# A change to a kernel

A Trainium2 kernel in raw Bass. Each change is traced through the code before it is run; then its result is given, and at the end why.

## The inputs

From the reference program:

~~~python
D_MODEL = 1024
BATCH = 1
SEQ = 512
DEPTH = 1
CHUNK = 64
N_MIXERS = 3
N_LAYERS_A = len(range(0, DEPTH, N_MIXERS))
N_LAYERS_B = len(range(1, DEPTH, N_MIXERS))
N_LAYERS_C = len(range(2, DEPTH, N_MIXERS))
RMS_EPS = 1e-6
D_FF = 4 * D_MODEL
CONV_W = 4
GDN_DK = 128
GDN_DV = 128
GDN_HEADS = D_MODEL // GDN_DK
GDN_QK = GDN_HEADS * GDN_DK
GDN_V = GDN_HEADS * GDN_DV
GDN_CONV_CH = 2 * GDN_QK + GDN_V
GDN_IN = GDN_CONV_CH + GDN_V + 2 * GDN_HEADS
S5_GROUP = 16
S5_GROUPS = D_MODEL // S5_GROUP
S5_STATE = 64
M2_INNER = 2 * D_MODEL
M2_HEAD_DIM = 64
M2_HEADS = M2_INNER // M2_HEAD_DIM
M2_GROUPS = 8
M2_HPG = M2_HEADS // M2_GROUPS
M2_STATE = 128
M2_BC = M2_GROUPS * M2_STATE
M2_CONV_CH = M2_INNER + 2 * M2_BC
M2_IN = M2_INNER + M2_CONV_CH + M2_HEADS
HEAD_DIM = 64
CONV_HEADS = 4
ATTN_HEADS = 8
SGU_HEADS = 4
CONV_W_2 = CONV_HEADS * HEAD_DIM
ATTN_W = ATTN_HEADS * HEAD_DIM
SGU_W = SGU_HEADS * HEAD_DIM
D_MIX = CONV_W_2 + ATTN_W + SGU_W
CONV_WIDTH = 3
def setup_inputs(seed=0):
    out = dict(first_inputs(seed))
    for name, value in second_inputs(seed + 1).items():
        if name != "x":
            out[name + "_2"] = value
    return out
def setup_inputs(seed=0):
    import zlib
    import numpy as np
    out = dict(_drawn_inputs(seed))
    spreads = {}
    factors = {'norm_mlp_g': 2.73,
     'gdn_o_norm_g': 3.709,
     'q_norm_g_2': 5.472,
     'k_norm_g_2': 7.43,
     'sgu_norm_g_2': 6.456,
     'sgu_b_2': 4.743,
     'norm3_g_2': 35.703}
    for name, (base, spread) in spreads.items():
        noise = np.random.default_rng([zlib.crc32(name.encode()), seed]).standard_normal(out[name].shape)
        drawn = base * np.exp(spread * noise) if base else spread * noise
        out[name] = __import__('jax').numpy.asarray(drawn.astype(out[name].dtype))
    for name, factor in factors.items():
        out[name] = (out[name] * factor).astype(out[name].dtype)
    return out
~~~

## The kernel

This version passes the check below. Parts that the changes do not touch are left out, as marked.

~~~python
from contextlib import ExitStack
import numpy as np
import concourse.bass as bass
from concourse import mybir
ACT = mybir.ActivationFunctionType
ALU = mybir.AluOpType
F32 = mybir.dt.float32
F32R = mybir.dt.float32r
P = 128
T = 512
D = 1024
KT = D // P
H = 8
C = T // P
# ... lines 15 to 17 left out
PAIRS = 4
TAPS = 4
HD = 64
TAPS2 = 3
LN_EXP = "natural_log_exp_and_others"
NEG = -1e30
# ... lines 24 to 36 left out
                      ("sgu_g", 2), ("a_log", 8), ("dt_b", 8)):
    PC[_name] = (_n, _n + _width)
    _n += _width
NPAR = _n
# ... lines 41 to 47 stand in the diff
            const, reg, per = const + reg * per, 0, 0
        assert per % 4 == 0
        self.const, self.reg, self.per = const, reg, per
    def plus(self, n):
# ... lines 52 to 58 left out
def build(nc, a, out):
    ctx = ExitStack()
    with ctx:
        def sb(name, shape, dt=F32):
            return ctx.enter_context(nc.sbuf_tensor(name, shape, dt))
        def bank(name):
            return ctx.enter_context(nc.psum_tensor(name, [P, T], F32))
        def sem(name):
            return ctx.enter_context(nc.semaphore(name))
        h = sb("h", [P, KT, T])
        xh, xl = sb("xh", [P, KT, T], F32R), sb("xl", [P, KT, T], F32R)
        yh, yl = sb("yh", [P, KT, T], F32R), sb("yl", [P, KT, T], F32R)
# ... lines 71 to 73 left out
        cst = sb("cst", [P, CST])
        keep = sb("kept", [P, 3 * P])
        par = sb("par", [P, NPAR + KT + 1])
        xpad = sb("xpad", [P, T + 4])
        work = sb("work", [P, 29 * T])
        ident, ones, tri = keep[:, 0:P], keep[:, P:2 * P], keep[:, 2 * P:3 * P]
        def W(n, m=1):
            return work[:, n * T:(n + m) * T]
        def ch(ap, c):
            return ap[:, c * P:(c + 1) * P]
# ... lines 84 to 108 left out
        Ti, TT, Xs, kb, kd, vb = W(16), W(17), W(18), W(19), W(20), W(21)
        nw, qd, vn, eg, osq, yb = W(22), W(23), W(24), W(25), W(26), W(27)
        S = W(28)[:, 0:P]
        tabs = W(28)[:, 128:288]
        tab5 = tabs.rearrange("p (x h) -> p x h", h=H)
        tcur = W(28)[:, 288:308]
        cwc = W(28)[:, 308:320]
        small = W(28)[:, 320:512]
# ... lines 117 to 119 left out
        ps = [bank(f"ps{n}") for n in range(6)]
        proj = nc.dram_tensor("proj", (P, KT, T), F32, kind="Internal").ap()
# ... lines 122 to 148 left out
        tt0_d, id_d = sem("tt_pairs"), sem("tt_identity")
        x_sq = sem("x_square_sums")
        s_keep = sem("kept_in")
        y_free = sem("yh_read")
# ... lines 153 to 161 stand in the diff
                                             sem("qk2_normed"))
        cv, y_hi, y_lo = sem("conv2_steps"), sem("y2_hi"), sem("y2_lo")
        gelu_d, sg_sq, sg_sum, sg_ln, sg_rs, sg_n, sg_tr, sg_w, sg_mm, sg_b, sg_y = (
            sem("gelu_done"), sem("sgu_squared"), sem("sgu_sums"), sem("sgu_ln"), sem("sgu_rstd"), sem("sgu_normed"),
            sem("sgu_transposed"), sem("sgu_masked"), sem("sgu_mm"), sem("sgu_biased"), sem("sgu_y"))
        p_in, p_hi, p_lo, ple_mm, ple_cp = sem("p_in"), sem("p_hi"), sem("p_lo"), sem("ple_tiles"), sem("ple_copied")
        pp_out, pp_in = [sem("proj_out0"), sem("proj_out1")], sem("proj_in")
        gate_s, gate_p, h_final = sem("gate_sigmoid"), sem("gated"), sem("h_final")
# ... lines 170 to 177 stand in the diff
        ph, pl = yh[:, 0:2, :], yl[:, 0:2, :]
        praw = W(12, 2).rearrange("p (k t) -> p k t", k=2)
        stage = [W(8, 4), W(12, 4)]
        pp = W(4, 8)
        pp3 = pp.rearrange("p (k t) -> p k t", t=T)
        gz = [W(14), W(15)]
        vtok, sgy = [W(12), W(13)], [W(14), W(15)]
        sg_cp = [sem("sgu_v_copied0"), sem("sgu_v_copied1")]
        def zps(n, kb, at, w):
# ... lines 187 to 197 stand in the diff
        def load_unit(sp, n, b):
            if not isinstance(n, int) or n >= 2:
                sp.wait_ge(lo_done, n - 1)
            sp.dma_start(raw[b][:].unsqueeze(1), a["weights"][:, bass.ds(n, 1), :]).then_inc(w_in[b], 16)
# ... lines 202 to 211 left out
        def split_hi(act, u):
# ... lines 213 to 215 left out
            nc.scalar.activation(slot(u)[0][:], raw[u.const % 2][:], ACT.Copy).then_inc(hi_done, 1)
        def split_lo(dve, u):
# ... lines 218 to 220 left out
            hi, lo = slot(u)
            nc.vector.tensor_tensor(lo[:], raw[u.const % 2][:], hi[:].bitcast(F32), ALU.subtract).then_inc(lo_done, 1)
# ... lines 223 to 226 left out
        def unit_steps(pe, u, mh, ml, gate=None, order=range(KT), freed=None):
            b, (whi, wlo), dst = u.const % 2, slot(u), accumulator(u)
            pe.wait_ge(lo_done, u.number(1))
            if not u.known_below(2) and dst is acc[b]:
                beside = u.per == 0 and u.const in (U_OUT1 + 6, U_OUT1 + 7)
                pe.wait_ge(evac[b], u.half(-2 if beside else 0))
            for n, k in enumerate(order):
                if gate is not None:
                    gate(k)
                hi, lo = ch(whi, k), ch(wlo, k)
# ... lines 237 to 248 left out
        def _(sp):
# ... lines 250 to 256 left out
            sp.dma_start(W(21)[:, 0:P], a["w_ab"]).then_inc(s_wab, 16)
            load_unit(sp, 1, 1)
            sp.dma_start(cst[:, 0:6 * HD], a["levels"]).then_inc(s_cst, 16)
            load_units(sp, 2, U_OUT1 + 4)
            sp.wait_ge(xs_d, H * 6)
            sp.dma_start(cst[:], a["cst2"]).then_inc(s_cst, 16)
# ... lines 263 to 275 left out
        def pe_gate_steps(pe):
            def mm():
                pe.wait_ge(g_dve, 1)
                for k in range(KT):
                    hi, lo = wh[3][:, k * 16:(k + 1) * 16], wl[3][:, k * 16:(k + 1) * 16]
# ... lines 281 to 293 left out
            def row():
                pe.wait_ge(g_dve, 8)
                nc.tensor.transpose(ps[4][0:64, 0:P], tabs[:, 0:64], ident).then_inc(g_pe, 1)
# ... lines 297 to 317 left out
        def pe_head_steps(pe, i, project):
            b = i - 1
            past = not isinstance(i, int) or i > 1
# ... lines 321 to 406 left out
            def os(c):
                def step():
# ... lines 409 to 412 left out
                    if c < C - 1:
                        nc.tensor.matmul(ps[4][:, 0:P], ch(kd, c), ch(vn, c), start=True, stop=True).then_inc(su_d, 1)
# ... lines 415 to 453 left out
        def pe_gdn(pe, i, head, project, out_steps=None):
# ... lines 455 to 490 left out
            if project:
                for _ in todo:
                    pass
        def pe_mlp(pe, base, g, x0, first, freed=None):
# ... lines 495 to 503 left out
            for n in range(KT):
# ... lines 505 to 509 left out
                run_unit(pe, u, yh, yl, gate, freed=freed if n == KT - 1 else None)
        def hid_count(base, g):
            return (0 if base == U_FF1 else FF_GROUPS * KT) + g * KT
        def rstd_mm(pe, sums):
            pe.wait_ge(accs_t, sums)
            nc.tensor.matmul(ps[0][:], ones, accb, start=True, stop=True).then_inc(rs_mm, 1)
        accb, rstd = W(27), W(28)
        yl_done = sem("hidden_split")
        hid_sq, hid_h = sem("hidden_squared"), sem("hidden_hi")
        def pe_pair_steps(pe, i):
            b = i - 1
            past = not isinstance(i, int) or i > 1
            def vtok():
# ... lines 523 to 525 left out
                for c in range(C):
                    last = nc.tensor.transpose(ch(ps[5], c), ch(vr, c), ident)
                last.then_inc(vt_mm, 1)
            def scores():
                pe.wait_ge(qk_n, i * 2)
# ... lines 531 to 561 stand in the diff
                pe.wait_ge(vt_d, i)
                if past:
                    pe.wait_ge(al_d, b)
                for kb, (_, _, at) in enumerate(ZAT):
                    for n in range(2):
# ... lines 567 to 573 stand in the diff
                pe.wait_ge(qk_ln, i * 2)
                pe.wait_ge(vt_d, i)
            nc.tensor.matmul(ps[n][:], blk, (qs, ks)[n], start=True, stop=True).then_inc(qk_sum, 1)
        def pe_proj(pe, n):
# ... lines 578 to 583 left out
            for m in range(4):
                for k in range(2):
                    hi, lo = ch(wh[u % 4], k * 4 + m), ch(wl[u % 4], k * 4 + m)
                    nc.tensor.matmul(ps[2 + m][:], hi, ph[:, k, :], start=(k == 0), stop=False)
# ... lines 588 to 595 stand in the diff
                pe.wait_ge(s_cst, 32)
                def gate(k):
                    pe.wait_ge(xl_done, 2 * KT + k + 1)
                pe_proj(pe, 0)
# ... lines 600 to 610 left out
                pe.wait_ge(tri_d, 2)
# ... lines 612 to 616 left out
            for at, step in enumerate(pe_pair_steps(pe, i)):
                step()
                for _ in range(ATT_FILL[at]):
                    next(todo)
                    done += 1
                    if normed and done in QK_AT:
                        pe_qk_sum(pe, i, QK_AT.index(done))
            for _ in todo:
                pass
        def pe_conv_sgu(pe):
            for t in range(2):
                pe.wait_ge(sg_sq, t + 1)
                nc.tensor.matmul(ps[5 - t][:], blk, (qs, ks)[t], start=True, stop=True).then_inc(sg_sum, 1)
            run_unit(pe, Unit(U_CONV + 4), xh, xl)
            for t in range(2):
                pe.wait_ge(sg_n, t + 1)
                for c in range(C):
                    last = nc.tensor.transpose(ch(ps[t], c), ch((qn, kn)[t], c), ident)
# ... lines 635 to 638 left out
            pe.wait_ge(al_d, PAIRS)
# ... lines 640 to 650 left out
        def mixed_gate(k):
            if k < 2:
                nc.tensor.wait_ge(y_lo, (1, 4)[k])
            elif k == 2:
                nc.tensor.wait_ge(al_d, PAIRS)
# ... lines 656 to 665 left out
        def _(pe):
# ... lines 667 to 699 left out
        def act_rstd(act, n, src, dst, scale):
            act.wait_ge(rs_mm, n)
            nc.scalar.activation(dst, src, ACT.Ln, scale=scale, bias=EPS).then_inc(lnd, 1)
            act.wait_ge(lnd, n)
            nc.scalar.activation(dst, dst, ACT.Exp, scale=-0.5).then_inc(rst, 1)
        def act_gate_steps(act):
            def s1():
                act.wait_ge(g_dve, 4)
                nc.scalar.activation(small[:, 64:96], small[:, 0:32], ACT.Abs).then_inc(g_act, 1)
                act.wait_ge(g_act, 2)
                nc.scalar.activation(small[:, 64:96], small[:, 64:96], ACT.Exp, scale=-1.0).then_inc(g_act, 1)
                act.wait_ge(g_act, 3)
                nc.scalar.activation(small[:, 64:96], small[:, 64:96], ACT.Ln, bias=1.0).then_inc(g_act, 1)
                nc.scalar.activation(small[:, 128:160], small[:, 32:64], ACT.Exp, scale=-1.0).then_inc(g_act, 1)
                nc.scalar.activation(small[:, 160:168], par[:, PC["a_log"][0]:PC["a_log"][1]], ACT.Exp).then_inc(g_act, 1)
            def s2():
                act.wait_ge(g_dve, 8)
                nc.scalar.activation(tabs[:, 64:96], tabs[:, 0:32], ACT.Exp).then_inc(g_act, 1)
                nc.scalar.activation(tabs[:, 96:160], tabs[:, 96:160], ACT.Exp).then_inc(g_act, 1)
            def s3():
                act.wait_ge(g_dve, 10)
                act.dma_start(rows.rearrange("s c h t -> (s c h) t"), W(23)[0:64, 0:P]).then_inc(g_dma, 16)
# ... lines 722 to 729 left out
        def act_decay(act, h):
# ... lines 731 to 738 left out
            nc.scalar.activation(dec, dec, ACT.Exp, scale=-1.0).then_inc(dec_d, 1)
        def act_knorm(act, h):
# ... lines 741 to 743 left out
            nc.scalar.activation(sqk, kap, ACT.Ln).then_inc(lnk_d, 1)
            act.wait_ge(lnk_d, h + 1)
            nc.scalar.activation(sqk, sqk, ACT.Exp, scale=0.5).then_inc(sk_d, 1)
        def act_onorm(act, i):
            act.wait_ge(oss_d, i)
            nc.scalar.activation(osq, ps[4][:], ACT.Ln, scale=1.0 / P, bias=EPS * EPS * P).then_inc(oln, 1)
            act.wait_ge(oln, i)
            nc.scalar.activation(osq, osq, ACT.Exp, scale=-0.5).then_inc(ors, 1)
        def act_gdn(act, i, head, project):
            b = i - 1
            past = not isinstance(i, int) or i > 1
            def xcopy():
                act.wait_ge(x_d, b * 6 + 6)
                act.wait_ge(tx_d, b * 6 + 5)
                nc.scalar.activation(Xs[HD:, 0:C * HD], ps[0][HD:, 0:C * HD], ACT.Copy).then_inc(xs_d, 1)
            def first_tap(n):
# ... lines 760 to 770 left out
                nc.scalar.activation(buf, xpad[:, 3:3 + T], ACT.Copy, scale=cwc[:, tap:tap + 1]).then_inc(tap3_d, 1)
            def vn_copy(c):
# ... lines 773 to 775 left out
                nc.scalar.activation(ch(vn, c), ch(ps[3], c), ACT.Copy, scale=rhoc[:, c:c + 1]).then_inc(vn_d, 1)
# ... lines 777 to 779 left out
            if not head:
# ... lines 781 to 797 left out
                nc.scalar.activation(eg, grow, ACT.Exp).then_inc(eg_d, 1)
# ... lines 799 to 821 left out
            nc.scalar.activation(sq, qc, ACT.Square, scale=EPS ** 0.5 * P).then_inc(qsq_d, 1)
# ... lines 823 to 850 left out
            if project:
                act.wait_ge(qd_d, i)
                nc.scalar.activation(eg, grow, ACT.Exp).then_inc(eg_d, 1)
# ... lines 854 to 876 left out
        def act_yh(act, i):
            act.wait_ge(yb_d, i)
            nc.scalar.activation(yh[:, bass.ds(i - 1, 1), :], yb.unsqueeze(1), ACT.Copy).then_inc(yh_d, 1)
        def act_nw(act, i):
# ... lines 881 to 883 left out
            nc.scalar.activation(nw[:, P:], ps[1][:, P:], ACT.Copy, scale=-1.0).then_inc(nw_d, 1)
# ... lines 885 to 890 left out
        def act_norm_tile(act, m, b, half, gname):
# ... lines 892 to 894 left out
            nc.scalar.activation(xh[:, m, :], h[:, m, :], ACT.Copy, scale=pc(gname, m)).then_inc(xh_done, 1)
            if n > KT:
                act.wait_ge(accs_t, n - KT)
            nc.scalar.activation(W(26), h[:, m, :], ACT.Square).then_inc(sqs, 1)
            if gname == "fn_g":
                if m > 0:
                    act.wait_ge(sums2, m)
                nc.scalar.activation(sq2, h[:, m, :], ACT.Square, scale=pc("fin_g", m)).then_inc(sqs2, 1)
        def act_mlp(act, base, g, first, last, gname):
            for n in range(KT):
# ... lines 905 to 914 left out
                nc.scalar.activation(yh[:, n, :], hs, ACT.Copy).then_inc(hid_h, 1)
            for n in range(KT):
# ... lines 917 to 919 left out
                if last and base == U_FF1 and n == KT - 1:
                    act.wait_ge(p_in, 16)
                    act.wait_ge(y_free, 1)
                    nc.scalar.activation(ph, praw, ACT.Copy).then_inc(p_hi, 1)
                if last:
                    act_norm_tile(act, n, u.const % 2, u.half(1), gname)
        hr, hs = W(24), W(25)
        def act_rsqrt(act, buf, src, scale, summed, summed_n, ln_sem, rs_sem, n):
            act.wait_ge(summed, summed_n)
            nc.scalar.activation(buf, src, ACT.Ln, scale=scale, bias=EPS).then_inc(ln_sem, 1)
            act.wait_ge(ln_sem, n)
            nc.scalar.activation(buf, buf, ACT.Exp, scale=-0.5).then_inc(rs_sem, 1)
        def act_proj(act, n):
# ... lines 933 to 936 left out
            for m in range(4):
# ... lines 938 to 941 left out
                nc.scalar.activation(ch5(stage[n], m), ps[2 + m][:], ACT.Copy).then_inc(ple_cp if m < 3 else evac[u % 2], 1)
            act.wait_ge(ple_cp, 3 * n + 3)
            act.wait_ge(evac[u % 2], u // 2 + 1)
            act.dma_start(proj[:, 4 * n:4 * n + 4, :], stage[n].rearrange("p (k t) -> p k t", t=T)).then_inc(pp_out[n], 16)
        def act_att(act, i, head, project):
            b = i - 1
            past = not isinstance(i, int) or i > 1
            normed = not (isinstance(i, int) and i == PAIRS)
            def hi(n):
# ... lines 951 to 977 stand in the diff
                act.wait_ge(evac[u.const % 2], u.half(1))
                if head:
                    act.wait_ge(qk_n, i * 2)
                nc.scalar.activation((qs, ks)[n], (qr, kr)[n], ACT.Square).then_inc(qk_sq, 1)
            def rsqrt(n):
                act_rsqrt(act, (qs, ks)[n], ps[n][:], 1.0 / HD, qk_sum, i * 2 + n + 1, qk_ln, qk_rs, i * 2 + n + 1)
            if not head:
# ... lines 985 to 987 left out
                hi(0)
                act_rsqrt(act, r1, r1, 1.0 / D, scale_d, 2, ln2, rs2, 2)
                hi(1)
                square(0)
                square(1)
                hi(2)
                rsqrt(0)
                rsqrt(1)
# ... lines 996 to 1003 stand in the diff
            if past:
# ... lines 1005 to 1018 stand in the diff
            if normed:
                rsqrt(1)
        def act_conv_sgu(act):
# ... lines 1022 to 1030 left out
            for t in range(2):
                act_rsqrt(act, (qs, ks)[t], ps[5 - t][:], 1.0 / HD, sg_sum, t + 1, sg_ln, sg_rs, t + 1)
            act.wait_ge(cv, 5)
            nc.scalar.activation(yh[:, 0, :], qr, ACT.Copy).then_inc(y_hi, 1)
            act.wait_ge(sg_tr, 1)
            nc.scalar.activation(vtok[0], ps[0][:], ACT.Copy).then_inc(sg_cp[0], 1)
            split_hi(act, Unit(U_CONV + 7))
            for t in range(2):
                act.wait_ge(sg_y, t + 1)
                nc.scalar.activation(yh[:, 6 + t, :], sgy[t], ACT.Copy).then_inc(y_hi, 1)
            act.wait_ge(cv, 10)
            nc.scalar.activation(yh[:, 1, :], kr, ACT.Copy).then_inc(y_hi, 1)
# ... lines 1043 to 1051 left out
        def _(act):
# ... lines 1053 to 1055 left out
            for k in range(KT):
                if k % 2 == 0:
                    act.wait_ge(s_x[k // 2], 16)
                nc.scalar.activation(xh[:, k, :], h[:, k, :], ACT.Copy, scale=pc("mix_g", k)).then_inc(xh_done, 1)
            act.wait_ge(s_wab, 16)
            nc.scalar.activation(wh[3][:, 0:P], W(21)[:, 0:P], ACT.Copy).then_inc(g_act, 1)
            split_hi(act, Unit(1))
            for k in range(KT):
                nc.scalar.activation(W(11 + k), h[:, k, :], ACT.Square).then_inc(sqs, 1)
# ... lines 1065 to 1095 left out
        def dve_gate_steps(dve):
            def s1():
                dve.wait_ge(g_pe, 1)
                nc.vector.tensor_tensor(W(22)[0:16, :], ps[1][0:16, :], xrstd[0:16, :], ALU.mult).then_inc(g_dve, 1)
            def s2a():
# ... lines 1101 to 1103 left out
                nc.vector.tensor_tensor(small[:, 0:32].rearrange("p (c h) -> p c h", c=C), src[:, 0], dtb,
                                        ALU.add).then_inc(g_dve, 1)
                nc.vector.tensor_copy(small[:, 32:64].rearrange("p (c h) -> p c h", c=C), src[:, 1]).then_inc(g_dve, 1)
            def s2b():
                dve.wait_ge(g_act, 6)
                nc.vector.scalar_tensor_tensor(out=small[:, 64:96], in0=small[:, 0:32], scalar=0.0, in1=small[:, 64:96],
                                               op0=ALU.max, op1=ALU.add).then_inc(g_sp, 1)
# ... lines 1111 to 1115 left out
                nc.vector.tensor_scalar(small[:, 128:160], small[:, 128:160], 1.0, None, ALU.add).then_inc(g_sp, 1)
                dve.wait_ge(g_sp, 2)
                nc.vector.reciprocal(tabs[:, 32:64], small[:, 128:160]).then_inc(g_dve, 1)
            def s2c():
# ... lines 1120 to 1124 left out
                nc.vector.tensor_tensor(tabs[:, 96:128], tabs[:, 128:160], tabs[:, 0:32], ALU.subtract).then_inc(g_dve, 1)
            def s3():
# ... lines 1127 to 1130 left out
                nc.vector.tensor_copy(W(23)[0:64, 0:P], ps[4][0:64, 0:P]).then_inc(g_dve, 1)
            return s1, s2a, s2b, s2c, s3
        g_sp = sem("gate_dve_inner")
        def dve_gdn(dve, i, head, project):
            b = i - 1
            past = not isinstance(i, int) or i > 1
            def take(n):
# ... lines 1138 to 1143 left out
                nc.vector.tensor_tensor(xpad[:, 3:3 + T], acc[u.const % 2][:], xrstd, ALU.mult).then_inc(evac[u.const % 2], 1)
# ... lines 1145 to 1150 left out
            def conv_steps(n):
# ... lines 1152 to 1156 left out
                for j in (2, 1, 0):
                    if j < 2:
                        dve.wait_ge(conv_st, i * 9 + 3 * n + 2 - j)
                    nc.vector.scalar_tensor_tensor(out=buf, in0=xpad[:, j:j + T], scalar=tap(j), in1=buf,
                                                   op0=ALU.mult, op1=ALU.add).then_inc(conv_st, 1)
# ... lines 1162 to 1165 left out
            def upd(n):
# ... lines 1167 to 1172 left out
                if n < 5:
                    nc.vector.tensor_tensor(chunk_halves(Ti, n, 0), packed(ps[1], n), chunk_halves(Ti, n, 0),
                                            ALU.add).then_inc(t_d, 1)
# ... lines 1176 to 1190 left out
            def next_tables():
                dve.wait_ge(conv_st, i * 9)
                nc.vector.tensor_copy(cwc.unsqueeze(2), cwall[:, :, bass.ds(i, 1)]).then_inc(cwc_d, 1)
                if head:
                    dve.wait_ge(ua_d, i)
                nc.vector.tensor_copy(tcg.unsqueeze(2), tab5[:, 0:C, bass.ds(i, 1)]).then_inc(tcg_d, 1)
# ... lines 1197 to 1202 left out
            def next_knorm():
                dve.wait_ge(ksq_d, i + 1)
                nc.vector.tensor_reduce(kap, c3(Xs), mybir.AxisListType.X, ALU.add).then_inc(kap_d, 1)
                dve.wait_ge(kap_d, i * 3 + 1)
                nc.vector.tensor_scalar(kap, kap, EPS, None, ALU.add).then_inc(kap_d, 1)
# ... lines 1208 to 1217 left out
            def next_pairs():
# ... lines 1219 to 1223 left out
                nc.vector.tensor_tensor(odd, odd, eye, ALU.add).then_inc(tt0_d, 1)
# ... lines 1225 to 1227 left out
            if not head:
# ... lines 1229 to 1241 left out
                nc.vector.tensor_copy(tcg.unsqueeze(2), tab5[:, 0:C, bass.ds(i, 1)]).then_inc(tcg_d, 1)
# ... lines 1243 to 1260 left out
            nc.vector.tensor_copy(tcur.unsqueeze(2), tab5[:, :, bass.ds(b, 1)]).then_inc(tcur_d, 1)
# ... lines 1262 to 1327 left out
            def state(c):
# ... lines 1329 to 1331 left out
                else:
                    dve.wait_ge(s_d, b * 3 + c)
                    nc.vector.scalar_tensor_tensor(out=S, in0=S, scalar=tc(4, c), in1=ps[4][:, 0:P],
                                                   op0=ALU.mult, op1=ALU.add).then_inc(s_d, 1)
# ... lines 1336 to 1347 left out
        def dve_osum(dve, i):
            dve.wait_ge(osq_d, i)
            dve.wait_ge(qsq_d, i)
            nc.vector.tensor_tensor(osq, osq, sq, ALU.add).then_inc(osum_d, 1)
# ... lines 1352 to 1359 left out
        def dve_yl(dve, i):
            b = i - 1
            dve.wait_ge(yh_d, i)
            nc.vector.tensor_tensor(yl[:, bass.ds(b, 1), :], yb.unsqueeze(1),
                                    yh[:, bass.ds(b, 1), :].bitcast(F32), ALU.subtract).then_inc(yl_d, 1)
# ... lines 1365 to 1369 left out
        def dve_stream_add(dve, m, u):
            b = u.const % 2
            dve.wait_ge(unit_done, u.number(1))
            nc.vector.tensor_tensor(h[:, m, :], accumulator(u)[:], h[:, m, :], ALU.add).then_inc(evac[b], 1)
        def dve_stream_norm(dve, m, gname):
# ... lines 1375 to 1377 left out
            nc.vector.scalar_tensor_tensor(out=xl[:, m, :], in0=h[:, m, :], scalar=pc(gname, m),
                                           in1=xh[:, m, :].bitcast(F32), op0=ALU.mult, op1=ALU.subtract).then_inc(xl_done, 1)
# ... lines 1380 to 1386 left out
            if gname == "fn_g":
# ... lines 1388 to 1390 left out
                else:
                    dve.wait_ge(sums2, m)
                    ins = nc.vector.tensor_tensor(sum2, sum2, sq2, ALU.add)
                ins.then_inc(sums2, 1)
        def dve_mlp(dve, base, g, first, last, gname):
            for n in range(KT):
# ... lines 1397 to 1408 left out
                nc.vector.tensor_tensor(yl[:, n, :], hs, yh[:, n, :].bitcast(F32), ALU.subtract).then_inc(yl_done, 1)
            for n in range(KT):
# ... lines 1411 to 1413 left out
                if last and base == U_FF1 and n == KT - 1:
                    dve.wait_ge(p_hi, 1)
                    nc.vector.tensor_tensor(pl, praw, ph.bitcast(F32), ALU.subtract).then_inc(p_lo, 1)
# ... lines 1417 to 1421 left out
        def dve_att(dve, i, head, project):
            b = i - 1
            past = not isinstance(i, int) or i > 1
# ... lines 1425 to 1441 stand in the diff
                    dve.wait_ge(z_d, i)
                nc.vector.scalar_tensor_tensor(out=(qn, kn)[n], in0=(qr, kr)[n], scalar=pc(("q_g8", "k_g")[n]),
                                               in1=(qs, ks)[n], op0=ALU.mult, op1=ALU.mult).then_inc(qk_n, 1)
            def gating():
# ... lines 1446 to 1449 left out
                else:
                    dst = uv.rearrange("p (j t) -> p j t", t=T)[:, bass.ds(i, 1), :]
                    nc.vector.tensor_tensor(dst, acc[u.const % 2][:].unsqueeze(1), tscale.unsqueeze(1), ALU.mult)\
                      .then_inc(evac[u.const % 2], 1)
            if not head:
# ... lines 1455 to 1473 left out
                dve.wait_ge(pp_out[0], 16)
                gating()
                for m in range(KT):
                    nc.vector.scalar_tensor_tensor(out=h[:, m, :], in0=h[:, m, :], scalar=pc("fin_g", m), in1=rf,
# ... lines 1478 to 1489 stand in the diff
            dve_take(dve, i, 2, vr if normed else conv_in[2])
            if not normed:
                dve_conv(dve, 0)
            lo(3)
            if normed:
                normal(1)
                gating()
# ... lines 1497 to 1508 stand in the diff
            last = U_CONV + 3 * t + 2
            for u in (last - 1, last):
                dve.wait_ge(evac[u % 2], u // 2 + 1)
            nc.vector.tensor_tensor(xpad[:, 3:3 + T], ci, hi_, ALU.mult).then_inc(cv, 1)
            dve.wait_ge(cv, 5 * t + 1)
            nc.vector.tensor_scalar(dst, xpad[:, 3:3 + T], pc("conv2_w", 3 * t + 2), None, ALU.mult).then_inc(cv, 1)
            for n, j in enumerate((1, 0)):
                dve.wait_ge(cv, 5 * t + 2 + n)
                nc.vector.scalar_tensor_tensor(out=dst, in0=xpad[:, 1 + j:1 + j + T], scalar=pc("conv2_w", 3 * t + j),
                                               in1=dst, op0=ALU.mult, op1=ALU.add).then_inc(cv, 1)
            dve.wait_ge(cv, 5 * t + 4)
            nc.vector.tensor_tensor(dst, dst, bi, ALU.mult).then_inc(cv, 1)
        def dve_conv_sgu(dve):
            def y_low(n, k, src):
                dve.wait_ge(y_hi, n + 1)
                nc.vector.tensor_tensor(yl[:, k, :], src, yh[:, k, :].bitcast(F32), ALU.subtract).then_inc(y_lo, 1)
            def gate(t):
                dve.wait_ge(sg_mm, t + 1)
                bias = bsT[:, t * P:(t + 1) * P].unsqueeze(1).broadcast_to([P, C, P])
                nc.vector.tensor_tensor(c3(sgy[t]), c3(ps[2 + t][:]), bias, ALU.add).then_inc(sg_b, 1)
# ... lines 1529 to 1531 left out
            nc.vector.tensor_tensor(c3(wsT), c3(wsT), over_chunks(tri), ALU.mult).then_inc(sg_w, 1)
            split_lo(dve, Unit(U_CONV + 6))
            for t in range(2):
                dve.wait_ge(sg_rs, t + 1)
                nc.vector.scalar_tensor_tensor(out=(qn, kn)[t], in0=ch5(uv, 2 + t), scalar=pc("sgu_g", t),
# ... lines 1537 to 1540 left out
            nc.vector.tensor_copy(vtok[1], ps[1][:]).then_inc(sg_cp[1], 1)
# ... lines 1542 to 1549 left out
        def dve_final(dve):
            def finish(n):
# ... lines 1552 to 1554 left out
                nc.vector.tensor_tensor(h[:, n, :], h[:, n, :], gz[n % 2], ALU.add).then_inc(h_final, 1)
# ... lines 1556 to 1565 left out
        def _(dve):
# ... lines 1567 to 1569 left out
            for k in range(KT):
                dve.wait_ge(xh_done, k + 1)
                nc.vector.scalar_tensor_tensor(out=xl[:, k, :], in0=h[:, k, :], scalar=pc("mix_g", k),
                                               in1=xh[:, k, :].bitcast(F32), op0=ALU.mult, op1=ALU.subtract).then_inc(xl_done, 1)
            dve.wait_ge(g_act, 1)
            nc.vector.tensor_tensor(wl[3][:, 0:P], W(21)[:, 0:P], wh[3][:, 0:P].bitcast(F32), ALU.subtract).then_inc(g_dve, 1)
            split_lo(dve, Unit(1))
            nc.vector.tensor_copy(cwc.unsqueeze(2), cwall[:, :, bass.ds(0, 1)]).then_inc(cwc_d, 1)
            dve.wait_ge(s_keep, 16)
            nc.vector.tensor_copy(c3(TT0), over_chunks(ident)).then_inc(id_d, 1)
            for k in range(1, KT):
# ... lines 1581 to 1583 left out
                nc.vector.tensor_tensor(accb, W(11) if k == 1 else accb, W(11 + k), ALU.add).then_inc(x_sq, 1)
# ... lines 1585 to 1626 left out
def constants():
    j, i = np.mgrid[0:P, 0:P]
    keep = np.concatenate([j == i, j >= 0, j <= i], axis=1).astype(np.float32)
    levels = []
    for n in range(LEVELS - 1):
        s = 1 << n
# ... lines 1633 to 1640 stand in the diff
        return w[row:row + D, col:col + P].reshape(KT, P, P).transpose(1, 0, 2).reshape(P, D)
    w_in, w_out, w1, w2, w_in2, w_out2, w12, w22, proj, gate = weights
    units = [unit(w_in, sec * D + i * P) for i in range(H) for sec in (1, 0, 2, 3)]
    units += [unit(w_out, m * P) for m in range(KT)]
# ... lines 1645 to 1647 left out
    units += [proj[:, n * T:(n + 1) * T].reshape(2, P, T).transpose(1, 0, 2).reshape(P, D) for n in range(2)]
    heads = 2 * HD * PAIRS
# ... lines 1650 to 1657 left out
    return np.stack(units, axis=1)
# ... lines 1659 to 1662 left out
def launch(x, bacc, run):
    def tiles(v):
        return np.asarray(v).reshape(-1, P).T
    x = {k: np.asarray(v) for k, v in x.items()}
    cw = x["gdn_conv_w"][0].reshape(TAPS, 3, H, P).transpose(3, 1, 0, 2).reshape(P, -1)
    cw2 = x["conv_w_2"][0].reshape(TAPS2, 2, P).transpose(2, 1, 0).reshape(P, -1)
    params = np.concatenate([
        tiles(x["norm_mix_g"][0]), tiles(x["norm_mlp_g"][0]), tiles(x["final_norm_g"]), tiles(x["norm1_g_2"][0]),
        tiles(x["norm2_g_2"][0]), tiles(x["norm3_g_2"][0]), cw, cw2, tiles(x["gdn_o_norm_g"][0]),
        tiles(np.tile(x["q_norm_g_2"][0], 2)), tiles(np.tile(x["k_norm_g_2"][0], 2)), tiles(x["sgu_norm_g_2"][0]),
        np.broadcast_to(x["gdn_a_log"][0], (P, H)), np.broadcast_to(x["gdn_dt_bias"][0], (P, H)),
    ], axis=1)
    keep, levels, second = constants()
    sgu_w = x["sgu_w_2"][0].transpose(2, 0, 1).reshape(P, -1)
    sgu_b = np.repeat(x["sgu_b_2"][0].reshape(2, 2, P), HD, axis=1).transpose(1, 0, 2).reshape(P, -1)
# ... lines 1678 to 1691 left out
~~~

## The check

Each version is built for the chip and then run in the instruction-level simulator with its race detector on. The run must end, and the outputs must be finite and agree with the reference within bounds. A version can fail by a data race, a semaphore race, a deadlock, NaN or inf, wrong values, a read of memory that it has not written, or a refusal by the build. The simulator fills memory that was never written with NaN and refuses most reads of bytes that still belong to an earlier tile.

## Change 1, to the kernel above

~~~diff
--- before.py
+++ after.py
@@ -41,7 +41,7 @@
 ZAT = ((0, 0, 0), (1, 0, T), (2, 0, 2 * T), (1, 3 * P, T + 3 * P))
 ZBANK = ((0, T), (T, T), (2 * T, 2 * P))
 ZW = 2 * T + 2 * P
-CST = 1280
+CST = 1024
 class Unit:
     def __init__(self, const, reg=0, per=0):
         if isinstance(reg, int):
@@ -153,9 +153,10 @@
         sqs2, sums2, rs2_mm, ln2, rs2 = (sem("squares2"), sem("sq_sums2"), sem("rstd2_mm"), sem("ln2_done"),
                                          sem("rstd2_ready"))
         scale_d, h_scaled = sem("token_scale"), sem("stream_scaled")
-        vt_mm, vt_d, z_d, abs_d, ez_d, lz_d, sp_d = (sem("v2_transposed"), sem("v2_copied"), sem("scores_ready"),
+        vt_mm, vt_d, z_d, abs_d, ez_d, lz_d, rl_d = (sem("v2_transposed"), sem("v2_copied"), sem("scores_ready"),
                                                     sem("abs_scores"), sem("exp_scores"), sem("ln_scores"),
-                                                    sem("softplus_done"))
+                                                    sem("relu_scores"))
+        sc_d, ew_d, tr_d = sem("suffix_scanned"), sem("weights_by_query"), sem("weights_transposed")
         lw_d, aw_d, av_d, ah_d, al_d = (sem("log_weights"), sem("weights_ready"), sem("attended"),
                                         sem("attended_hi"), sem("attended_lo"))
         qk_sq, qk_sum, qk_ln, qk_rs, qk_n = (sem("qk2_squared"), sem("qk2_sums"), sem("qk2_ln"), sem("qk2_rstd"),
@@ -170,8 +171,9 @@
         qr, kr, qs, ks = W(0), W(1), W(2), W(3)
         qn, kn, vr, vt = W(4), W(5), W(6), W(7)
         uv = W(8, 4)
-        az, spz = W(12, 3)[:, 0:ZW], W(15, 3)[:, 0:ZW]
-        aw = [W(18, 3)[:, 0:ZW], W(26, 3)[:, 0:ZW]]
+        az = [W(12, 3)[:, 0:ZW], W(15, 3)[:, 0:ZW]]
+        rz = [W(18, 3)[:, 0:ZW], W(26, 3)[:, 0:ZW]]
+        aw = az
         tscale = W(22)
         conv_in = [W(n) for n in (23, 24, 25, 6, 26, 27)]
         sq2, sum2, rf, r1 = W(20), W(19), W(18), W(17)
@@ -187,11 +189,12 @@
             return ps[3 * n + ZAT[kb][0]][:, at:at + w]
         def zbank(n, z):
             return ps[3 * n + z][:, 0:ZBANK[z][1]]
-        sph, spl = [yh[:, k, :] for k in (0, 1, 6)], [yl[:, k, :] for k in (0, 1, 6)]
-        ntri_r, nones_r, negm_r, ident_r = (ch(yh[:, 7, :], n) for n in range(4))
-        sh_d, sl_d, tri_d = sem("softplus_hi"), sem("softplus_lo"), sem("triangle_copied")
-        blk = ch(cst, 3)
-        wsT, bsT = cst[:, 4 * P:8 * P], cst[:, 8 * P:10 * P]
+        negm_r, ident_r = (ch(yh[:, 7, :], n) for n in range(2))
+        tri_d = sem("mask_copied")
+        blk = ch(cst, 1)
+        wsT, bsT = cst[:, 2 * P:6 * P], cst[:, 6 * P:8 * P]
+        def q_region(j):
+            return ZAT[j][2], T - j * P
         block = ctx.enter_context(nc.Block())
         def exists(u):
             return u.per != 0 or u.const < U_END
@@ -531,31 +534,28 @@
                 if past:
                     pe.wait_ge(aw_d, b * 2)
                     pe.wait_ge(al_d, b)
-                for kb in (0, 1, 3, 2):
-                    if kb == 2:
+                for j in (0, 1, 3, 2):
+                    qb = C - 1 - j
+                    if j == 2:
                         pe.wait_ge(vt_d, i)
                     for n in range(2):
                         rows_ = slice(HD * n, HD * (n + 1))
-                        nc.tensor.matmul(zps(n, kb, ZAT[kb][1], T - kb * P), ch(kn, kb)[rows_, :], qn[rows_, kb * P:],
-                                         start=(kb < 3), stop=False, skip_group_check=True)
+                        nc.tensor.matmul(zps(n, j, ZAT[j][1], T - j * P), ch(qn, qb)[rows_, :], kn[rows_, 0:T - j * P],
+                                         start=(j < 3), stop=False, skip_group_check=True)
                 for n in range(2):
-                    for kb in range(C):
-                        last = nc.tensor.matmul(zps(n, kb, ZAT[kb][1], P), ident_r, negm_r, start=False, stop=False,
-                                                skip_group_check=True)
+                    for j in range(C):
+                        last = nc.tensor.matmul(zps(n, j, ZAT[j][1] + (C - 1 - j) * P, P), ident_r, negm_r, start=False,
+                                                stop=True, skip_group_check=True)
                 last.then_inc(z_d, 1)
-            def suffix(n):
+            def turn(n):
                 def step():
-                    for part, ready in ((sph, sh_d), (spl, sl_d)):
-                        pe.wait_ge(ready, (b * 2 + n + 1) * 3)
-                        for kb, (z, at, _) in enumerate(ZAT):
-                            for k2 in range(kb, C):
-                                z2, at2, _ = ZAT[k2]
-                                last = nc.tensor.matmul(zps(n, kb, at + (k2 - kb) * P, T - k2 * P),
-                                                        ntri_r if k2 == kb else nones_r,
-                                                        part[z2][:, at2:at2 + T - k2 * P],
-                                                        start=False, stop=(part is spl and k2 == C - 1),
-                                                        skip_group_check=True)
-                    last.then_inc(lw_d, 1)
+                    pe.wait_ge(ew_d, (b * 2 + n + 1) * 3)
+                    for kb in (0, 1, 3, 2):
+                        for qb in range(kb, C):
+                            at = ZAT[C - 1 - qb][2] + kb * P
+                            last = nc.tensor.transpose(zps(n, kb, ZAT[kb][1] + (qb - kb) * P, P), rz[n][:, at:at + P], ident)
+                        if kb != 1:
+                            last.then_inc(tr_d, 1)
                 return step
             def attend():
                 pe.wait_ge(aw_d, i * 2)
@@ -567,7 +567,7 @@
                         last = nc.tensor.matmul(ps[3][HD * n:HD * (n + 1), kb * P:], ch(vt, kb)[:, HD * n:HD * (n + 1)],
                                                 aw[n][:, at:at + T - kb * P], start=(kb == 0), stop=(kb == C - 1))
                 last.then_inc(av_d, 1)
-            return [vtok, scores, suffix(0), suffix(1), attend]
+            return [vtok, scores, turn(0), turn(1), attend]
         def pe_qk_sum(pe, i, n):
             pe.wait_ge(qk_sq, i * 2 + n + 1)
             if not isinstance(i, int) or i > 0:
@@ -588,8 +588,8 @@
                     nc.tensor.matmul(ps[2 + m][:], hi, pl[:, k, :], start=False, stop=False)
                     mm = nc.tensor.matmul(ps[2 + m][:], lo, ph[:, k, :], start=False, stop=(k == 1))
                 mm.then_inc(unit_done if m == 3 else ple_mm, 1)
-        ATT_FILL = [0, 10, 7, 3, 12]
-        QK_AT = (21, 25)
+        ATT_FILL = [0, 14, 7, 4, 7]
+        QK_AT = (22, 26)
         def pe_att(pe, i, head, project):
             normed = not (isinstance(i, int) and i == PAIRS)
             if not head:
@@ -951,27 +951,23 @@
                 split_hi(act, Unit(U_ATT + n + 2, i, 4))
             def soft(n):
                 act.wait_ge(z_d, i)
-                if n > 0 or past:
-                    act.wait_ge(sp_d, (b * 2 + n) * 3)
-                for z, (at, w) in enumerate(ZBANK):
-                    last = nc.scalar.activation(az[:, at:at + w], zbank(n, z), ACT.Abs)
-                last.then_inc(abs_d, 1)
-                act.wait_ge(abs_d, b * 2 + n + 1)
-                nc.scalar.activation(az, az, ACT.Exp, scale=-1.0).then_inc(ez_d, 1)
-                act.wait_ge(ez_d, b * 2 + n + 1)
-                for at, w in ZBANK:
-                    nc.scalar.activation(az[:, at:at + w], az[:, at:at + w], ACT.Ln, bias=1.0).then_inc(lz_d, 1)
-                if n > 0 or past:
-                    act.wait_ge(lw_d, b * 2 + n)
-                for z, (at, w) in enumerate(ZBANK):
-                    act.wait_ge(sp_d, (b * 2 + n) * 3 + z + 1)
-                    nc.scalar.activation(sph[z][:, 0:w], spz[:, at:at + w], ACT.Copy).then_inc(sh_d, 1)
-            def weights(n):
-                act.wait_ge(lw_d, b * 2 + n + 1)
                 if past:
                     act.wait_ge(av_d, b)
                 for z, (at, w) in enumerate(ZBANK):
-                    last = nc.scalar.activation(aw[n][:, at:at + w], zbank(n, z), ACT.Exp)
+                    nc.scalar.activation(az[n][:, at:at + w], zbank(n, z), ACT.Abs).then_inc(abs_d, 1)
+                act.wait_ge(abs_d, (b * 2 + n) * 3 + 3)
+                nc.scalar.activation(az[n], az[n], ACT.Exp, scale=-1.0).then_inc(ez_d, 1)
+                act.wait_ge(ez_d, b * 2 + n + 1)
+                for at, w in ZBANK:
+                    nc.scalar.activation(az[n][:, at:at + w], az[n][:, at:at + w], ACT.Ln, bias=1.0).then_inc(lz_d, 1)
+            def weights(n):
+                for z, (at, w) in enumerate(ZBANK):
+                    act.wait_ge(lw_d, (b * 2 + n) * 3 + z + 1)
+                    nc.scalar.activation(rz[n][:, at:at + w], rz[n][:, at:at + w], ACT.Exp).then_inc(ew_d, 1)
+            def turned(n):
+                for z, (at, w) in enumerate(ZBANK):
+                    act.wait_ge(tr_d, (b * 2 + n) * 3 + z + 1)
+                    last = nc.scalar.activation(aw[n][:, at:at + w], zbank(n, z), ACT.Copy)
                 last.then_inc(aw_d, 1)
             def square(n):
                 u = Unit(U_ATT + n, i, 4)
@@ -996,8 +992,8 @@
                 hi(3)
                 act.wait_ge(pp_out[1], 16)
                 act.wait_ge(s_cst, 32)
-                nc.scalar.activation(yh[:, 7, 0:3 * P], cst[:, 0:3 * P], ACT.Copy).then_inc(tri_d, 1)
-                nc.scalar.activation(yh[:, 7, 3 * P:], ident, ACT.Copy).then_inc(tri_d, 1)
+                nc.scalar.activation(negm_r, ch(cst, 0), ACT.Copy).then_inc(tri_d, 1)
+                nc.scalar.activation(ident_r, ident, ACT.Copy).then_inc(tri_d, 1)
                 return
             hi(0)
             act.wait_ge(vt_mm, i)
@@ -1005,14 +1001,17 @@
                 act.wait_ge(av_d, b)
             nc.scalar.activation(vt, ps[5][:], ACT.Copy).then_inc(vt_d, 1)
             soft(0)
-            hi(1)
             soft(1)
             weights(0)
+            hi(1)
             if normed:
                 square(0)
+            turned(0)
+            weights(1)
+            if normed:
                 square(1)
             hi(2)
-            weights(1)
+            turned(1)
             if normed:
                 rsqrt(0)
             hi(3)
@@ -1425,17 +1424,36 @@
             normed = not (isinstance(i, int) and i == PAIRS)
             def lo(n):
                 split_lo(dve, Unit(U_ATT + n + 2, i, 4))
-            def softplus(n):
-                if n > 0 or past:
-                    dve.wait_ge(sl_d, (b * 2 + n) * 3)
+            def relu(n):
+                if past:
+                    dve.wait_ge(tr_d, b * 6)
+                else:
+                    dve.wait_ge(h_scaled, KT)
                 for z, (at, w) in enumerate(ZBANK):
-                    dve.wait_ge(lz_d, (b * 2 + n) * 3 + z + 1)
-                    nc.vector.scalar_tensor_tensor(out=spz[:, at:at + w], in0=zbank(n, z), scalar=0.0,
-                                                   in1=az[:, at:at + w], op0=ALU.max, op1=ALU.add).then_inc(sp_d, 1)
-                for z, (at, w) in enumerate(ZBANK):
-                    dve.wait_ge(sh_d, (b * 2 + n) * 3 + z + 1)
-                    nc.vector.tensor_tensor(spl[z][:, 0:w], spz[:, at:at + w], sph[z][:, 0:w].bitcast(F32),
-                                            ALU.subtract).then_inc(sl_d, 1)
+                    dve.wait_ge(abs_d, (b * 2 + n) * 3 + z + 1)
+                    nc.vector.tensor_scalar(rz[n][:, at:at + w], zbank(n, z), 0.0, None, ALU.max).then_inc(rl_d, 1)
+            def suffix(n):
+                def scan(j):
+                    at, w = q_region(j)
+                    sums = rz[n][:, at:at + w][:, ::-1]
+                    nc.vector.tensor_tensor_scan(out=sums, data0=az[n][:, at:at + w][:, ::-1], data1=sums, initial=0.0,
+                                                 op0=ALU.add, op1=ALU.add).then_inc(sc_d, 1)
+                def weight(z, scanned):
+                    at, w = ZBANK[z]
+                    dve.wait_ge(sc_d, (b * 2 + n) * 4 + scanned)
+                    nc.vector.tensor_tensor(rz[n][:, at:at + w], zbank(n, z), rz[n][:, at:at + w],
+                                            ALU.subtract).then_inc(lw_d, 1)
+                dve.wait_ge(rl_d, (b * 2 + n) * 3 + 3)
+                dve.wait_ge(lz_d, (b * 2 + n) * 3 + 1)
+                scan(0)
+                dve.wait_ge(lz_d, (b * 2 + n) * 3 + 2)
+                scan(1)
+                scan(3)
+                weight(0, 1)
+                dve.wait_ge(lz_d, (b * 2 + n) * 3 + 3)
+                scan(2)
+                weight(1, 3)
+                weight(2, 4)
             def normal(n):
                 dve.wait_ge(qk_rs, i * 2 + n + 1)
                 if head:
@@ -1478,12 +1496,20 @@
                                                    op0=ALU.mult, op1=ALU.mult).then_inc(h_scaled, 1)
                 return
             lo(0)
-            softplus(0)
+            relu(0)
+            suffix(0)
             dve_take(dve, i, 0, qr if normed else conv_in[0])
+            relu(1)
+            suffix(1)
             lo(1)
             dve_take(dve, i, 1, kr if normed else conv_in[1])
-            softplus(1)
             lo(2)
+            dve.wait_ge(av_d, i)
+            nc.vector.tensor_scalar(yh[:, bass.ds(b + 2, 1), :], ps[3][:].unsqueeze(1), 1.0, None, ALU.mult)\
+              .then_inc(ah_d, 1)
+            dve.wait_ge(ah_d, i)
+            nc.vector.tensor_tensor(yl[:, bass.ds(b + 2, 1), :], ps[3][:].unsqueeze(1),
+                                    yh[:, bass.ds(b + 2, 1), :].bitcast(F32), ALU.subtract).then_inc(al_d, 1)
             if normed:
                 normal(0)
                 dve.wait_ge(vt_mm, i)
@@ -1497,12 +1523,6 @@
             else:
                 dve.wait_ge(vt_mm, PAIRS)
                 dve_take(dve, i, 3, conv_in[3])
-            dve.wait_ge(av_d, i)
-            nc.vector.tensor_scalar(yh[:, bass.ds(b + 2, 1), :], ps[3][:].unsqueeze(1), 1.0, None, ALU.mult)\
-              .then_inc(ah_d, 1)
-            dve.wait_ge(ah_d, i)
-            nc.vector.tensor_tensor(yl[:, bass.ds(b + 2, 1), :], ps[3][:].unsqueeze(1),
-                                    yh[:, bass.ds(b + 2, 1), :].bitcast(F32), ALU.subtract).then_inc(al_d, 1)
         def dve_conv(dve, t):
             ci, hi_, bi = conv_in[3 * t:3 * t + 3]
             dst = (qr, kr)[t]
@@ -1633,8 +1653,7 @@
         m = (j // (2 * s) == i // (2 * s)) & (j // s % 2 == 0) & (i // s % 2 == 1)
         levels.append(m[:, 1::2] if n == 0 else m.T.reshape(P, -1, 2, s)[:, :, 0].reshape(P, HD))
     levels = np.where(np.concatenate(levels, axis=1), np.float32(-1), np.float32(0))
-    second = np.concatenate([np.where(j >= i, -1.0, 0.0), np.full((P, P), -1.0), np.where(i <= j, NEG, 0.0),
-                             np.where(j // HD == i // HD, 1.0, 0.0)], axis=1).astype(np.float32)
+    second = np.concatenate([np.where(i >= j, NEG, 0.0), np.where(j // HD == i // HD, 1.0, 0.0)], axis=1).astype(np.float32)
     return keep, levels, second
 def pack(weights):
     def unit(w, col, row=0):
~~~

### Trace

1. Hunks in order.
- `CST` 1280→1024.
- Semaphores: `sp_d` goes; `rl_d`, `sc_d`, `ew_d`, `tr_d` arrive.
- `az` becomes W12–14 and W15–17; `rz` is W18–20 and W26–28; `aw = az`.
- `sph/spl`, `sh_d/sl_d` go; `negm_r`, `ident_r` are in yh[7]; `blk`, `wsT`, `bsT` move; `q_region` is new.
- PE: scores by query block, masks, `turn` transposes; `ATT_FILL`, `QK_AT`.
- ACT: `soft`, `weights`, `turned`; mask copy; new order.
- DVE: `relu`, `suffix` scans; `ah/al` moved earlier.
- `constants()`: `second` shrinks to 2P.

2. Widths. `second` is 2·128 = 256, `sgu_w` 4·128 = 512, `sgu_b` repeats to (2,128,128) and becomes 256 columns; the sum is 1024 = `CST`. `blk = ch(cst, 1)` is columns 128–255, `wsT` 256–767, `bsT` 768–1023. The levels need 384 columns. The concatenation itself is left out.

3. Score layout. j=0: qb=3, bank 0, 512 keys. j=1: qb=2, bank 1, 384 keys. j=3: qb=0, bank 1 at 384, 128 keys. j=2: qb=1, bank 2, 256 keys. Output partition is the query, column the key. Does j=3 with `start=False` accumulate on stale data? Order is 0, 1, 3, 2; j=1's start clears bank 1's bits (the Trainium skill, PSUM page: the whole 2 KiB bank), so j=3 overwrites its disjoint columns. Mask offset `ZAT[j][1] + (C-1-j)*P`: 384, 256, 128, and 384+0 for j=3, each the diagonal key block. The mask is NEG for `i >= j`, with j the partition (query) and i the key: the old rule (query <= key) turned over.

4. Mathematics. The old `ntri` summed softplus over key' >= key. The new scan runs over reversed keys, state = az + state + relu, inclusive, over region 0..(qb+1)P. Masked keys add max(-1e30,0)+ln(1+0)=0, and their weight is exp(-1e30−sum)=0. The same formula results, all finite.

5. Scan waits. `scan(0)` covers 0–511 after lz 1; `scan(1)` 512–895 and `scan(3)` 896–1023 after lz 2; `scan(2)` 1024–1279 after lz 3; all after rl 3. sc_d values: 1, 2, 3, 4. `weight(0,1)`, `weight(1,3)`, `weight(2,4)` wait for exactly the scans of their bank. The base is 4 per n. The in-place output has the same pattern as `data1`, element for element. Both SBUF inputs start at partition 0, so no quadrant hazard. `[:, ::-1]` makes a step of −1; the skill's VectorE page speaks of step ±1 as an ordinary pattern, though whether the builder's slicing accepts it is not settled by printed lines.

6. Turn. `at = ZAT[C-1-qb][2] + kb*P` selects (query qb, key kb); kb=1, qb=2 reads 512+128=640, and writes bank 1 at 128. The target layout is that of `attend`. tr_d rises after kb=0 (bank 0), after kb=3 (bank 1, following kb=1) and after kb=2 (bank 2), matching `turned`'s z+1. Does a transpose overwrite scores still being read? `ew_d` at (2b+n+1)·3 follows all three `lw_d`, which follow DVE's reads; the Abs reads precede through `lz_d`. Closed.

7. Bank conflicts. `relu` waits `abs_d` (2b+n)·3+z+1 per bank, so ACT is already on another bank. `turned` reads bank z only after its last transpose. No overlap.

8. `qk_sum(0)` moved: fills cumulate 0, 14, 21, 25, 32, and count 22 now lies after `turn(1)` but before `attend`. Before, counts 21 and 25 lay after attend (cumulative 20), behind its `aw_d` wait. It writes ps[0], which `turned(0)` reads. `square(0)` precedes `turned(0)`, so `qk_sq` does not protect it. What does? `turn(1)` waits `ew_d` (2b+2)·3, made by `weights(1)`, which ACT queues after `turned(0)`. The skill states that ScalarE's queue is strict FIFO, but issue order is not by itself completion order. `turned(0)` has three copies and the last carries aw_d; the ew increments come from later ACTIVATEs of the same in-order pipe, and `weights(1)` ends three long instructions later. The kernel already puts one increment on the last of several activations (`last.then_inc(aw_d, 1)`), relying on that engine completing in order, and the check passed it. Closed on that model, with a small residue. `qk_sum(1)` at 26 follows attend's `aw_d` wait.

9. Progress, middle trip. PE: scores, steps 1–14 (units 0 and part of 1). DVE: lo(0), relu(0), suffix(0), take(0) on unit 0 done at step 8. ACT: soft(0), soft(1), weights(0), hi(1), square(0) on take(0). PE turn(0) needs ew(0), then steps 15–21: step 17 needs take(0), issued by DVE before relu(1). ACT turned(0) needs turn(0); weights(1) needs suffix(1), which needs soft(1) and, in DVE's order, take(0). PE turn(1), steps 22–25: step 25 needs lo(1) and take(1); lo(1) needs hi(1), already done, and take(1) needs unit 1 at step 16. ACT square(1) needs take(1); hi(2); turned(1). PE attend; DVE's `av_d` wait sits behind lo(2), which needs hi(2), before turned(1). rsqrt(0) needs qk_sum at 22. No cycle.

10. Buffer reuse. `rz` is rewritten after `tr_d` b·6, all six increments of the previous trip. `az` is rewritten after `av_d` b. `turned` overwrites az after tr, behind the scans. vtok goes to ps[5] after attend's `aw_d` i·2; scores wait `aw_d` b·2 and `al_d` b, so ps[3] is free.

11. First trip. `rf` is W18, read by the h scaling; `relu` waits `h_scaled` KT. stage[1] is W12–15; ACT waits `pp_out[1]`. `r1` is W17, now under az[1] written by ACT: its DVE reader is left out, but z_d needs qk_n 2, made from values scaled by `tscale`. The printed names give no later use of r1. W26–28 are rewritten by DVE after the norms they served.

12. After the last trip: vtok[0]=W12 overlaps aw[0]; its write waits `sg_tr`, queued on PE after attend, whose output DVE has also awaited. conv_in[4], [5] at W26–27 lie behind DVE's `av_d` 4. yh[7] is rewritten after `sg_y`, far behind the masks. Who else used `sph`, `sp_d` or `sh_d`? No printed use survives.

13. Legality. Transposes are fp32 with `ident` into fp32 PSUM, like vtok's. `weight` has one PSUM input only, `relu` one. The mask operands are f32r tiles written by ACT, awaited through `tri_d` 2.

14. Weighing: no fault found. The riskiest new access is qk_sum(0)'s write of ps[0], closed by `pe.wait_ge(ew_d, (b * 2 + n + 1) * 3)` in turn(1); the reversed slice is the other residue. The forecast is a pass.

Verdict before the run: it passes the check (chance of passing: 83 in 100).

### Result

The version passed the check. It also gave the right result on a Trainium2 chip.

## Why change 1 passed

A near version failed with a data race:

~~~text
RaceCondition: Single-core race (core 0)
WRITE(work) without proper synchronization with prior op READ(work) which is DVE instruction #762, but this WRITE is only synchronized with DVE instructions through #753.
Prior Instruction I-7952 : DVE TensorScalarPtr out=[dt.float32@h_set+3584:[[4096, 128], [1, 512]]] in=[dt.float32@h_set+3584:[[4096, 128], [1, 512]], dt.float32@par_set+23:[[180, 128], [1, 1]], dt.float32@work_set+9216:[[14848, 128], [1, 512]]] op0=AluOpType.mult reverse0=False op1=AluOpType.mult reverse1=False apply_transpose=False is_tensor_scalar_addr=False is_scalar_tensor_tensor=True is_tensor_tensor_scan=False negate_second_output=False  update:S[stream_scaled]++1
[cut]
~~~

From that version to this one:

~~~diff
--- before.py
+++ after.py
@@ -955,7 +955,6 @@
                     act.wait_ge(av_d, b)
                 for z, (at, w) in enumerate(ZBANK):
-                    last = nc.scalar.activation(az[n][:, at:at + w], zbank(n, z), ACT.Abs)
-                last.then_inc(abs_d, 1)
-                act.wait_ge(abs_d, b * 2 + n + 1)
+                    nc.scalar.activation(az[n][:, at:at + w], zbank(n, z), ACT.Abs).then_inc(abs_d, 1)
+                act.wait_ge(abs_d, (b * 2 + n) * 3 + 3)
                 nc.scalar.activation(az[n], az[n], ACT.Exp, scale=-1.0).then_inc(ez_d, 1)
                 act.wait_ge(ez_d, b * 2 + n + 1)
@@ -1427,8 +1426,10 @@
                 split_lo(dve, Unit(U_ATT + n + 2, i, 4))
             def relu(n):
-                dve.wait_ge(z_d, i)
                 if past:
                     dve.wait_ge(tr_d, b * 6)
+                else:
+                    dve.wait_ge(h_scaled, KT)
                 for z, (at, w) in enumerate(ZBANK):
+                    dve.wait_ge(abs_d, (b * 2 + n) * 3 + z + 1)
                     nc.vector.tensor_scalar(rz[n][:, at:at + w], zbank(n, z), 0.0, None, ALU.max).then_inc(rl_d, 1)
             def suffix(n):
@@ -1497,7 +1498,7 @@
             lo(0)
             relu(0)
-            relu(1)
             suffix(0)
             dve_take(dve, i, 0, qr if normed else conv_in[0])
+            relu(1)
             suffix(1)
             lo(1)
~~~

The easiest break is the first trip. `rf` is W(18), and `rz[0]` is `W(18, 3)`, so `relu(0)` overwrites the factor that the scaling of `h` reads. Both are DVE instructions, but issue order alone does not satisfy the checker. The passing version has `dve.wait_ge(h_scaled, KT)`, and the eight scalings each increment `h_scaled`, so all eight reads are complete.

The near version waited only on `z_d` in the first trip. Its message names instruction #762, a read of work+9216, which is 18·512, together with h+3584, which is 7·512. That is the last scaling, m = 7, incrementing `stream_scaled`. The write, which the message does not identify, is likely the first `tensor_scalar` of `relu(0)`, ordered only through #753.

The rule comes from the message: a DVE write needs a synchronized path even to a prior read on its own engine. In the old kernel W18 was next written by ACT's `weights`, behind `lw_d`, and no DVE write came so early.

The same hunk's per-bank `abs_d` wait keeps DVE off a bank that ACT reads. The Trainium skill's PSUM page says such reads collide; no run shows that fault separately. Whether the near version would harm a chip was not run.

The trace in hindsight. The forecast was right. Step 11 decided it: `rf` is W18 and "`relu` waits `h_scaled` KT", which is 8 increments for 8 scalings. Recounted: fills 0, 14, 21, 25, 32; scans ending at 512, 896, 1024 and 1280; scan counts 1 to 4; `cst` 1024 columns. Step 14 ranked the `ps[0]` write of `qk_sum(0)` first, whereas the near run broke at W18. The pass settles the reversed slice in step 5 for the build, and step 8's reliance on `ew_d` after `turned(0)`. Steps 2 and 11 rested on left-out lines: the final concatenation and the reader of `r1`. Step 11's remark on W26–28 was also partly assumed.

To carry over. When a change moves an engine's new write onto a slot aliased by a set-up buffer, find that buffer's last reader, even on the same engine, and check that a wait counts its completion before the first trip's write.
